# A change to a kernel

A Trainium2 kernel in raw Bass for eight cores. Each change is traced through the code before it is run; then its result is given, and at the end why.

## The inputs

From the reference program:

~~~python
D_MODEL = 2048
BATCH = 1
SEQ = 8192
DEPTH = 1
PLE_DIM = 256
CONV_A_WIDTH = 1024
CONV_A_K = 3
CONF_WIDTH = 1024
CONF_K = 31
D_FF = -(-8 * D_MODEL // (3 * 256)) * 256
EPS = 1e-6
LN_EPS = 1e-5
IN_SPLIT_SIZES = (
    CONV_A_WIDTH,
    CONV_A_WIDTH,
    CONV_A_WIDTH,
    CONF_WIDTH,
    CONF_WIDTH,
    D_MODEL,
    D_MODEL,
)
IN_COLS = sum(IN_SPLIT_SIZES)
def setup_inputs(seed: int = 0) -> dict:
    key = jax.random.key(seed)
    ks = jax.random.split(key, 24)
    f32 = jnp.float32
    L = DEPTH
    def nrm(k, shape, scale):
        return jax.random.normal(k, shape, f32) * scale
    def gain(k, shape):
        return 1.0 + 0.02 * jax.random.normal(k, shape, f32)
    return {
        "x": jax.random.normal(ks[0], (BATCH, SEQ, D_MODEL), f32),
        "p": jax.random.normal(ks[1], (DEPTH, BATCH, SEQ, PLE_DIM), f32),
        "g_mix": gain(ks[2], (L, D_MODEL)),
        "w_in": nrm(ks[3], (L, D_MODEL, IN_COLS), D_MODEL ** -0.5),
        "conv_a_w": nrm(ks[4], (L, CONV_A_K, CONV_A_WIDTH), CONV_A_K ** -0.5),
        "w_out_a": nrm(ks[5], (L, CONV_A_WIDTH, D_MODEL), CONV_A_WIDTH ** -0.5),
        "b_glu": nrm(ks[6], (L, 2 * CONF_WIDTH), 0.02),
        "conf_dw_w": nrm(ks[7], (L, CONF_K, CONF_WIDTH), CONF_K ** -0.5),
        "conf_dw_b": nrm(ks[8], (L, CONF_WIDTH), 0.02),
        "conf_ln_g": gain(ks[9], (L, CONF_WIDTH)),
        "conf_ln_b": nrm(ks[10], (L, CONF_WIDTH), 0.02),
        "w_pw_b": nrm(ks[11], (L, CONF_WIDTH, D_MODEL), CONF_WIDTH ** -0.5),
        "b_pw_b": nrm(ks[12], (L, D_MODEL), 0.02),
        "w_o": nrm(ks[13], (L, D_MODEL, D_MODEL), D_MODEL ** -0.5),
        "g_ffn": gain(ks[14], (L, D_MODEL)),
        "w_gate": nrm(ks[15], (L, D_MODEL, D_FF), D_MODEL ** -0.5),
        "w_up": nrm(ks[16], (L, D_MODEL, D_FF), D_MODEL ** -0.5),
        "w_down": nrm(ks[17], (L, D_FF, D_MODEL), D_FF ** -0.5),
        "g_ple": gain(ks[18], (L, D_MODEL)),
        "w_ple_gate": nrm(ks[19], (L, D_MODEL, D_MODEL), D_MODEL ** -0.5),
        "w_ple_proj": nrm(ks[20], (L, PLE_DIM, D_MODEL), PLE_DIM ** -0.5),
        "g_final": gain(ks[21], (D_MODEL,)),
    }
~~~

## The kernel

This version passes the check below. Parts that the changes do not touch are left out, as marked.

~~~python
import numpy as np
import concourse.bass as bass
import concourse.mybir as mybir
from concourse.bass_utils import run_bass_kernel_spmd
F32 = mybir.dt.float32
BF16 = mybir.dt.bfloat16
AF = mybir.ActivationFunctionType
ALU = mybir.AluOpType
NCORES = 8
D = 2048
SEQ = 8192
T = SEQ // NCORES
HALO = 32
TE = T + HALO
KC = D // 128
CW = 1024
NJ = CW // 128
DFF = 5632
NF = DFF // 128
PLE = 256
EPS = 1e-6
LN_EPS = 1e-5
NP = 4
TP = TE // NP
HP = HALO // NP
TQ = T // NP
SLOT = 2048
NBASE = 10
NRING = 18
BLOCKS = [4, 8, 8, 8, 8, 8]
BLK0 = [sum(BLOCKS[:b]) for b in range(len(BLOCKS))]
LASTB = len(BLOCKS) - 1
# ... lines 33 to 57 left out
PLAN = _plan()
PIDX = {nm: i for i, nm in enumerate(PLAN)}
NLOAD = len(PLAN)
NPRE = PIDX[("fg", 0)]
WTOT = NLOAD * SLOT
CBASE = {"ah": 0, "ab": 8, "ac": 16, "gv": 24, "gg": 32, "ga": 40, "gb": 56}
def _kc(w):
    k, c = w.shape
    return w.reshape(k // 128, 128, c).transpose(1, 0, 2).reshape(128, -1)
# ... lines 67 to 93 left out
P_BV, P_BG, P_CA, P_DWB, P_LNG, P_LNB, P_BPW, P_G = 0, 8, 16, 40, 72, 104, 136, 152
P_HM = P_G + 64
NPRM = P_HM + HALO
def _fm(v, n):
    return np.asarray(v, np.float32).reshape(n, 128).T
def _ph(v):
    return np.tile(np.asarray(v, np.float32).reshape(CW // 32, 32).T, (NP, 1))
def _prep_prm(conv_a_w, b_glu, conf_dw_b, conf_ln_g, conf_ln_b, b_pw_b, gains):
    prm = np.zeros((128, NPRM), np.float32)
    prm[:, P_BV:P_BV + 8] = _fm(b_glu[:CW], 8)
    prm[:, P_BG:P_BG + 8] = _fm(b_glu[CW:], 8)
    prm[:, P_CA:P_CA + 24] = conv_a_w.reshape(3, 8, 128).transpose(2, 1, 0).reshape(128, 24)
    prm[:, P_DWB:P_DWB + 32] = _ph(conf_dw_b)
    prm[:, P_LNG:P_LNG + 32] = _ph(conf_ln_g)
    prm[:, P_LNB:P_LNB + 32] = _ph(conf_ln_b)
    prm[:, P_BPW:P_BPW + 16] = _fm(b_pw_b, 16)
    for n in range(4):
        prm[:, P_G + 16 * n:P_G + 16 * n + 16] = _fm(gains[n], 16)
    return prm
DS = list(range(-8, 1))
ND = len(DS)
def _prep_taps(conf_dw_w):
    w = np.asarray(conf_dw_w, np.float32).reshape(31, CW // 32, 32)
    tab = np.zeros((NP, 32, CW // 32, ND, NP), np.float32)
    for di, d in enumerate(DS):
        for p in range(NP):
            for q in range(NP):
                k = 30 + 4 * d + p - q
                if 0 <= k <= 30:
                    tab[p, :, :, di, q] = w[k].T
    return tab.reshape(128, -1)
# ... lines 125 to 145 left out
REL = _last_uses()
def _slots():
    at, prev, holder = [], [], {}
    for i in range(NLOAD):
        if i < NPRE:
            s = i % NBASE
        else:
            q = (i - NPRE) % NRING
            s = (NPRE + q) % NBASE if q < NBASE else q
        at.append(s)
        prev.append(holder.get(s, -1 if s >= NBASE else None))
        holder[s] = i
    return at, prev
SLOT_OF, PREV = _slots()
USES = {}
for _i in range(NLOAD):
    USES[_i] = sum(1 for _q in range(_i + 1) if SLOT_OF[_q] == SLOT_OF[_i])
TG = [(0, 384), (384, 384), (768, 256)]
def build():
    nc = bass.Bass("TRN2", target_bir_lowering=False)
    x_d = nc.dram_tensor("x_ph", [128, NP, KC, TP], F32, kind="ExternalInput").ap()
    xr_d = nc.dram_tensor("x_res", [128, KC, T], F32, kind="ExternalInput").ap()
    p_d = nc.dram_tensor("p_c", [128, 2, T], F32, kind="ExternalInput").ap()
    w_d = nc.dram_tensor("wflat", [128, WTOT], F32, kind="ExternalInput").ap()
    tab_d = nc.dram_tensor("taps", [128, 32 * ND * NP], F32, kind="ExternalInput").ap()
    prm_d = nc.dram_tensor("prm", [128, NPRM], F32, kind="ExternalInput").ap()
    out_d = nc.dram_tensor("out", [128, KC, T], F32, kind="ExternalOutput").ap()
    NB4 = 53200
    big = nc.alloc_sbuf_tensor("big", [128, NB4], F32)
    def reg(off, nbytes, dt=F32):
        assert off % 4 == 0 and nbytes % 4 == 0 and (off + nbytes) <= NB4 * 4, (off, nbytes)
        v = big[:, off // 4:(off + nbytes) // 4]
        return v.bitcast(BF16) if dt == BF16 else v
    O_NT, O_YA, O_VP, O_M, O_P = 40960, 74752, 91136, 123904, 156672
    O_S = O_P + 10944
# ... lines 181 to 188 left out
    hT = reg(O_NT, 65536).rearrange("p (k t) -> p k t", k=16)
    hgA = reg(O_NT + 65536, 16384, BF16).rearrange("p (k t) -> p k t", k=8)
    hgB = reg(O_S, 16384, BF16).rearrange("p (k t) -> p k t", k=8)
    def hg(c):
        return hgA[:, c, :] if c < 8 else hgB[:, c - 8, :]
    prm = reg(O_P, NPRM * 4)
# ... lines 195 to 198 left out
    rb = reg(O_P + 6720, 4096)
# ... lines 200 to 210 left out
    NDG = len(dg)
# ... lines 212 to 240 left out
    pgs = [reg(O_S + 24576 + 2048 * i, 2048) for i in range(2)]
    psg = [reg(O_S + 28672 + 2048 * i, 2048) for i in range(2)]
    ptp = sr
    sqp = [reg(O_S + 16384 + 2048 * i, 2048) for i in range(2)]
    accp = reg(O_S + 20480, 4096)
    bank = [nc.alloc_psum_tensor(f"bank{i}", [128, 512], F32) for i in range(8)]
    sem = nc.alloc_semaphore
# ... lines 248 to 263 left out
                                                        sem("l_inv"), sem("l_nm"))
    z_mul, z_add, z_v = sem("z_mul"), sem("z_add"), sem("z_v")
    ga_dve, gb_dve = sem("ga_dve"), sem("gb_dve")
    ga_full, ga_act, ya_full, ya_dve = sem("ga_full"), sem("ga_act"), sem("ya_full"), sem("ya_dve")
    gb_full, gb_act, yb_full, yb_dve, s_m = sem("gb_full"), sem("gb_act"), sem("yb_full"), sem("yb_dve"), sem("s_m")
    o_full, o_dve, o_hg, o_sq, o_acc = sem("o_full"), sem("o_dve"), sem("o_hg"), sem("o_sq"), sem("o_acc")
    n_ss, n_std, n_inv = sem("n_ss"), sem("n_std"), sem("n_inv")
    fg_full, fg_dve, f_sl, f_sr, fu_full, fu_dve = (sem("fg_full"), sem("fg_dve"), sem("f_sl"), sem("f_sr"), sem("fu_full"),
                                                    sem("fu_dve"))
    fd_full, fd_dve, d_hg, d_sq, d_acc = sem("fd_full"), sem("fd_dve"), sem("d_hg"), sem("d_sq"), sem("d_acc")
    pg_full, pg_dve, pg_act, pp_full, pp_dve, p_h = (sem("pg_full"), sem("pg_dve"), sem("pg_act"), sem("pp_full"), sem("pp_dve"),
                                                     sem("p_h"))
    p_gn, p_sq2, y_pool = sem("p_gn"), sem("p_sq2"), sem("y_pool")
    p_sq, p_acc, y_ss, y_std, y_inv, y_out = sem("p_sq"), sem("p_acc"), sem("y_ss"), sem("y_std"), sem("y_inv"), sem("y_out")
    def loaded(nm):
        i = PIDX[nm]
        return d_w[SLOT_OF[i]], 16 * USES[i]
    def wt(nm, k):
        return slots[SLOT_OF[PIDX[nm]]].rearrange("p (k c) -> p k c", k=k)
    order = [(0, 0), (0, 1), (1, 0), (1, 1), (0, 2), (1, 2), (2, 0), (2, 1), (2, 2), (0, 3), (1, 3), (2, 3)]
    order += [(j, h) for j in range(3, NJ) for h in range(NP)]
    def nb(j, h):
        return order.index((j, h))
    def released(i):
        kind, k = PLAN[i]
# ... lines 289 to 317 left out
    def down(b):
        n = 16 // BLOCKS[b]
        if b == LASTB:
            return [(c, tt) for tt in range(2) for c in range(16)]
        return [(n * q + s, tt) for q in range(16 // n) for tt in range(2) for s in range(n)]
    def mm(e, out, pairs):
        r = None
        n = len(pairs)
        for i, (l, rh) in enumerate(pairs):
            r = e.matmul(out, lhsT=l, rhs=rh, start=(i == 0), stop=(i == n - 1))
        return r
    half = [slice(0, 512), slice(512, 1024)]
    main = slice(HP, TP)
    def xh(kc, tt):
        return xg[:, kc, 2 * tt:2 * tt + 2, main]
    def rh(tt):
        return rq[:, 2 * tt:2 * tt + 2, main]
    def v2(ap):
        return ap.rearrange("p (q t) -> p q t", q=2)
    A3 = [(slice(0, 2), main, 0, 512), (slice(2, 3), slice(HP - 1, TP), 512, TQ + 1), (slice(3, 4), slice(HP - 1, TP), 513 + TQ, TQ + 1)]
    def tensor_program(e):
        e.wait_ge(s_cst, 1)
        def gg(j, h):
            n = nb(j, h)
            if h == 0:
                e.wait_ge(*loaded(("gg", j)))
            if n >= 3:
                e.wait_ge(gg_dve, n - 2)
            w = wt(("gg", j), 16)
            for kc in range(16):
                if j == 0:
                    e.wait_ge(x_g, 16 * h + kc + 1)
                r = e.matmul(bank[n % 3][:, 0:TP], lhsT=w[:, kc, :], rhs=xg[:, kc, h, :], start=(kc == 0), stop=(kc == 15))
            r.then_inc(gg_full, 1)
        def gv(j, h):
            n = nb(j, h)
            if h == 0:
                e.wait_ge(*loaded(("gv", j)))
            if n >= 3:
                e.wait_ge(gv_dve, n - 2)
            w = wt(("gv", j), 16)
            mm(e, bank[3 + n % 3][:, 0:TP], [(w[:, kc, :], xg[:, kc, h, :]) for kc in range(16)]).then_inc(gv_full, 1)
        def xsum(h):
            e.wait_ge(x_add, 3 * h + 3)
            if h >= 2:
                e.wait_ge(x_std, h - 1)
            mm(e, bank[6 + h % 2][:, 0:TP], [(ones, xacc[h % 2][:, k, :]) for k in range(4)]).then_inc(x_ss, 1)
        def conv_b(j):
            e.wait_ge(d_up[j % 4], 256 * (j // 4 + 1))
            for g in range(4):
                i = 4 * j + g
                e.wait_ge(s_diag, i + 1)
                if j and g % 2 == 0:
                    e.wait_ge(cv_act, 4 * (j - 1) + g + 2)
                w = dg[i % NDG]
                r = mm(e, bank[6 + g // 2][:, TQ * (g % 2):TQ * (g % 2 + 1)],
                       [(w[:, di, :], up[:, j % 4, g, HP + d:HP + d + TQ]) for di, d in enumerate(DS)])
                if g % 2:
                    r.then_inc(cv_full, 1)
# ... lines 377 to 407 left out
        def sums():
            e.wait_ge(v_s1, 10)
            e.wait_ge(v_s2, 10)
            mm(e, bank[6][:, 0:TQ], [(bones, s1[:, 0:TQ])])
            mm(e, bank[7][:, 0:TQ], [(bones, s2[:, 0:TQ])]).then_inc(l_full, 1)
# ... lines 413 to 446 left out
        for c in range(KC):
# ... lines 448 to 463 left out
            for tt in range(2):
                if c:
                    e.wait_ge(gb_dve, 2 * (c - 1) + tt + 1)
                mm(e, bank[4 + tt][:, :], [(w[:, kc, :], xh(kc, tt)) for kc in range(16)]).then_inc(gb_full, 1)
            e.wait_ge(*loaded(("yb", c // 2)))
            w = wt(("yb", c // 2), 16)
# ... lines 470 to 472 left out
            for tt in range(2):
                if c:
                    e.wait_ge(yb_dve, 2 * (c - 1) + tt + 1)
                mm(e, bank[6 + tt][:, :], [(w[:, 8 * (c % 2) + k, :], vT[:, k, half[tt]]) for k in range(8)]).then_inc(yb_full, 1)
        e.wait_ge(ga_dve, 32)
        e.wait_ge(ya_dve, 32)
# ... lines 479 to 495 left out
        for b, nblock in enumerate(BLOCKS):
            for f in range(BLK0[b], BLK0[b] + nblock):
                for tt in range(2):
# ... lines 499 to 511 left out
                    if i == 0:
                        for s in range(2):
                            e.wait_ge(o_acc, 31 + s)
                            e.matmul(bank[6 + s][:, :], lhsT=ones, rhs=acco[:, half[s]], start=True, stop=True).then_inc(n_ss, 1)
                    if tt == 0:
                        e.wait_ge(*loaded(("fu", f)))
                    if i >= 2:
                        e.wait_ge(fu_dve, i - 1)
                    w = wt(("fu", f), 16)
                    mm(e, bank[2 + tt][:, :], [(w[:, kc, :], hg(kc)[:, half[tt]]) for kc in range(16)]).then_inc(fu_full, 1)
            if b == 0:
                e.wait_ge(n_std, 2)
            n = 16 // nblock
            for gi, (c, tt) in enumerate(down(b)):
# ... lines 526 to 535 left out
                   ).then_inc(fd_full, 1)
                if b == LASTB and gi == 20:
                    e.wait_ge(fg_dve, 2 * NF)
                    e.wait_ge(d_acc, 16)
                    e.matmul(bank[0][:, :], lhsT=ones, rhs=accd[:, half[0]], start=True, stop=True).then_inc(n_ss, 1)
        e.wait_ge(fd_dve, 32 * len(BLOCKS))
        g = 0
        for tg, (t0, tn) in enumerate(TG):
            ts = slice(t0, t0 + tn)
            for c in range(KC):
                if tg == 0:
                    e.wait_ge(*loaded(("pg", c)))
                if g >= 3:
                    e.wait_ge(pg_dve, g - 2)
                w = wt(("pg", c), 16)
                for kc in range(16):
                    if g == 0 and kc == 0:
                        e.wait_ge(d_hg, 16)
                    if tg == 1 and c == 0 and kc == 0:
                        e.wait_ge(d_hg, 32)
                    r = e.matmul(bank[1 + g % 3][:, 0:tn], lhsT=w[:, kc, :], rhs=hg(kc)[:, ts], start=(kc == 0), stop=(kc == 15))
                r.then_inc(pg_full, 1)
                if tg == 0 and c % 8 == 0:
                    e.wait_ge(*loaded(("pp", c // 8)))
                if g == 0:
                    e.wait_ge(d_p, 16)
                if g >= 3:
                    e.wait_ge(pp_dve, g - 2)
                w = wt(("pp", c // 8), 16)
                mm(e, bank[4 + g % 3][:, 0:tn], [(w[:, 2 * (c % 8) + k, :], pT[:, k, ts]) for k in range(2)]).then_inc(pp_full, 1)
                if g == 1:
                    e.wait_ge(d_acc, 32)
                    e.matmul(bank[7][:, :], lhsT=ones, rhs=accd[:, half[1]], start=True, stop=True).then_inc(n_ss, 1)
                if tg and c == 2:
                    q0, qn = TG[tg - 1]
                    e.wait_ge(p_acc, 16 * tg)
                    e.wait_ge(n_std, 4)
                    if tg == 2:
                        e.wait_ge(y_std, 1)
                    e.matmul(bank[0][:, 0:qn], lhsT=ones, rhs=accp[:, q0:q0 + qn], start=True, stop=True).then_inc(y_ss, 1)
                g += 1
        q0, qn = TG[2]
        e.wait_ge(p_acc, 46)
        e.matmul(bank[7][:, 0:qn], lhsT=ones, rhs=accp[:, q0:q0 + qn], start=True, stop=False)
        e.wait_ge(p_sq, 47)
        e.matmul(bank[7][:, 0:qn], lhsT=ones, rhs=sqp[0][:, 0:qn], start=False, stop=False)
        e.wait_ge(p_sq2, 1)
        e.matmul(bank[7][:, 0:qn], lhsT=ones, rhs=sqp[1][:, 0:qn], start=False, stop=True).then_inc(y_ss, 1)
    def gpsimd_program(e):
        e.dma_start(out=slots[0], in_=w_d[:, 0:SLOT]).then_inc(d_w[0], 16)
        e.memset(ones, 1.0)
        e.memset(epsr, EPS)
# ... lines 588 to 599 left out
        def load():
            i = at[0]
            at[0] = i + 1
            if PREV[i] == -1:
                e.wait_ge(o_full, 32)
            elif PREV[i] is not None:
                e.wait_ge(*released(PREV[i]))
            e.dma_start(out=slots[SLOT_OF[i]], in_=w_d[:, i * SLOT:(i + 1) * SLOT]).then_inc(d_w[SLOT_OF[i]], 16)
        def loads_after(nm):
            while at[0] < NLOAD:
                p = PREV[at[0]]
                if p == -1:
                    if REL[nm] < REL[("o", KC - 1)]:
                        return
                elif p is not None and REL[PLAN[p]] > REL[nm]:
                    return
                load()
# ... lines 617 to 630 left out
        def diag(i):
            if i >= NDG:
                q = i - NDG
                e.wait_ge(cv_full, 2 * (q // 4) + q % 4 // 2 + 1)
            e.tensor_tensor(out=dg[i % NDG].rearrange("p d (q c) -> p (d q) c", q=NP), in0=mk3,
                            in1=tab[:, i, :].unsqueeze(2).to_broadcast([128, ND * NP, 32]), op=ALU.mult).then_inc(s_diag, 1)
        e.wait_ge(s_idn, 1)
        e.wait_ge(d_tab, 16)
# ... lines 639 to 649 left out
        for j in range(NJ):
# ... lines 651 to 659 left out
            else:
                e.wait_ge(v_s1, j)
                e.tensor_tensor(out=s1, in0=s1, in1=vj, op=ALU.add).then_inc(v_s1, 1)
                e.wait_ge(v_s2, j)
                e.tensor_tensor(out=s2, in0=s2, in1=vsq[j % 2], op=ALU.add).then_inc(v_s2, 1)
        loads_after(("gv", 7))
        for i, n in ((0, 512), (1, 256)):
            e.wait_ge(v_s1, NJ + i)
            e.tensor_tensor(out=s1[:, 0:n], in0=s1[:, 0:n], in1=s1[:, n:2 * n], op=ALU.add).then_inc(v_s1, 1)
            e.wait_ge(v_s2, NJ + i)
            e.tensor_tensor(out=s2[:, 0:n], in0=s2[:, 0:n], in1=s2[:, n:2 * n], op=ALU.add).then_inc(v_s2, 1)
        def zmul(j):
            if j == 0:
                e.wait_ge(l_inv, 1)
            if j >= 2:
                e.wait_ge(z_v, 4 * (j - 1))
            e.tensor_tensor(out=zb[j % 2], in0=vpre[:, j, :, :], in1=lrs.unsqueeze(1).to_broadcast([128, 4, TQ]),
                            op=ALU.mult).then_inc(z_mul, 1)
        for j in range(NJ):
            if 3 <= j < 7:
# ... lines 680 to 682 left out
        for c in range(KC):
            for tt in range(2):
# ... lines 685 to 687 left out
                if i == 0:
                    for q in range(4):
                        e.wait_ge(d_vt[q], 512)
                    e.wait_ge(l_nm, 1)
                e.tensor_tensor(out=mT[:, c, half[tt]], in0=t1[i % 2], in1=t2[i % 2], op=ALU.add).then_inc(s_m, 1)
            loads_after(("gb", c))
        for c in range(KC):
            for tt in range(2):
                if c:
                    e.wait_ge(o_sq, 2 * c + tt + 1)
                    e.wait_ge(o_acc, 2 * (c - 1) + tt + 1)
                    e.tensor_tensor(out=acco[:, half[tt]], in0=acco[:, half[tt]], in1=sqo[tt], op=ALU.add).then_inc(o_acc, 1)
                else:
                    e.wait_ge(o_sq, tt + 1)
                    e.tensor_copy(out=acco[:, half[tt]], in_=sqo[tt]).then_inc(o_acc, 1)
            loads_after(("o", c))
        e.wait_ge(n_inv, 2)
        for b, nblock in enumerate(BLOCKS):
            for f in range(BLK0[b], BLK0[b] + nblock):
                for tt in range(2):
                    i = 2 * f + tt
                    e.wait_ge(f_sl, i + 1)
                    if i >= 2:
                        e.wait_ge(fu_dve, i - 1)
                    e.tensor_tensor(out=sr[tt], in0=sl[tt], in1=rb[:, half[tt]], op=ALU.mult).then_inc(f_sr, 1)
                loads_after(("fg", f))
            if b < LASTB:
                for q in range(nblock):
                    loads_after(("fd", (b, q)))
        for tt in range(2):
            for c in range(KC):
                i = 16 * tt + c
                e.wait_ge(d_sq, i + 1)
                if c:
                    e.wait_ge(d_acc, i)
                    e.tensor_tensor(out=accd[:, half[tt]], in0=accd[:, half[tt]], in1=sqd[i % 2], op=ALU.add).then_inc(d_acc, 1)
                else:
                    if i == 0:
                        e.wait_ge(f_sr, 2 * NF)
                    e.tensor_copy(out=accd[:, half[tt]], in_=sqd[i % 2]).then_inc(d_acc, 1)
            loads_after(("fu", NF - 1))
            if tt:
                for q in range(8):
                    loads_after(("fd", (LASTB, q)))
        assert at[0] == NLOAD, at
        def last(tg, c):
            q0, qn = TG[tg]
            hs = hT[:, c:c + 2, q0:q0 + qn]
            e.tensor_tensor(out=hs, in0=hs, in1=rb[:, q0:q0 + qn].unsqueeze(1).to_broadcast([128, 2, qn]), op=ALU.mult).then_inc(y_pool, 1)
        g = 0
        for tg, (t0, tn) in enumerate(TG):
            ts = slice(t0, t0 + tn)
            for c in range(KC if tg < 2 else KC - 2):
                e.wait_ge(p_sq, g + 1)
                if c:
                    e.wait_ge(p_acc, g)
                    e.tensor_tensor(out=accp[:, ts], in0=accp[:, ts], in1=sqp[g % 2][:, 0:tn], op=ALU.add).then_inc(p_acc, 1)
                else:
                    e.tensor_copy(out=accp[:, ts], in_=sqp[g % 2][:, 0:tn]).then_inc(p_acc, 1)
                if tg and c in (7, 9, 11):
                    if c == 7:
                        e.wait_ge(y_inv, tg)
                        e.wait_ge(p_gn, 16 * tg)
                    last(tg - 1, c + 3)
                g += 1
        e.wait_ge(y_inv, 3)
        e.wait_ge(p_gn, 48)
        last(2, 12)
        last(2, 14)
    def scalar_program(e):
        e.wait_ge(s_cst, 1)
        e.wait_ge(d_prm, 16)
        def xsquare(h, q):
            e.wait_ge(d_x[h][q], 16)
            if q == 0:
                if h >= 2:
                    e.wait_ge(x_ss, h - 1)
                out = xacc[h % 2]
            else:
                n = 3 * h + q - 1
                if n >= 2:
                    e.wait_ge(x_add, n - 1)
                out = xsq[n % 2]
            e.activation(out=out, in_=xT[:, h, 4 * q:4 * q + 4, :], func=AF.Square).then_inc(x_sq, 1)
        def table(n, func):
            e.activation(out=scr[:, n:n + 1], in_=epsr, func=func)
        def umask(j):
            e.wait_ge(gv_dve, nb(j, NP - 1) + 1)
            e.activation(out=u[:, j % 4, :, 0:HP], in_=u[:, j % 4, :, 0:HP], func=AF.Copy, scale=prm[:, P_HM:P_HM + 1]).then_inc(u_msk, 1)
        def xstd(h):
            e.wait_ge(x_ss, h + 1)
            e.activation(out=rq[:, h, :], in_=bank[6 + h % 2][:, 0:TP], func=AF.Sqrt, bias=epsr, scale=1.0 / D).then_inc(x_std, 1)
        def sig_b(j, h):
            n = nb(j, h)
            e.wait_ge(gg_dve, n + 1)
            if n >= 4:
                e.wait_ge(gv_dve, n - 3)
            e.activation(out=sg[n % 4], in_=gt[n % 2], func=AF.Sigmoid, bias=prm[:, P_BG + j:P_BG + j + 1]).then_inc(gg_act, 1)
        def evict_b(j):
            for g in range(4):
                i = 4 * j + g
                e.wait_ge(cv_full, 2 * j + g // 2 + 1)
                e.activation(out=vpre[:, j, g, :], in_=bank[6 + g // 2][:, TQ * (g % 2):TQ * (g % 2 + 1)], func=AF.Identity,
                             bias=prm[:, P_DWB + i:P_DWB + i + 1]).then_inc(cv_act, 1)
            e.wait_ge(cv_act, 4 * j + 4)
            if j >= 2:
                e.wait_ge(v_s2, j - 1)
            e.activation(out=vsq[j % 2], in_=vpre[:, j, :, :].rearrange("p g t -> p (g t)"), func=AF.Square).then_inc(v_sq, 1)
        for q in range(4):
            xsquare(0, q)
# ... lines 798 to 832 left out
        e.wait_ge(x_inv, 4)
        e.activation(out=rq2, in_=rq, func=AF.Square).then_inc(x_r2, 1)
        e.wait_ge(x_g, 64)
        for j in range(3, NJ):
# ... lines 837 to 843 left out
        def zsilu(j):
            e.wait_ge(z_add, j + 1)
            if j >= 4:
                e.wait_ge(d_vt[j % 4], 256 * (j // 4))
            for g in range(4):
                i = 4 * j + g
                e.activation(out=vq[:, j % 4, g, :], in_=zb[j % 2][:, g, :], func=AF.Silu, bias=prm[:, P_LNB + i:P_LNB + i + 1],
                             scale=prm[:, P_LNG + i:P_LNG + i + 1]).then_inc(z_v, 1)
        evict_b(7)
        e.wait_ge(l_full, 1)
        e.activation(out=lnm, in_=bank[6][:, 0:TQ], func=AF.Copy, scale=1.0 / CW).then_inc(l_mean, 1)
        e.activation(out=lvar, in_=bank[6][:, 0:TQ], func=AF.Square, scale=1.0 / CW).then_inc(l_msq, 1)
        e.wait_ge(l_var, 1)
        e.activation(out=lrs, in_=lvar, func=AF.Sqrt, bias=epsl, scale=1.0).then_inc(l_std, 1)
        for j in range(NJ):
            zsilu(j)
        for c in range(KC):
            for tt in range(2):
                i = 2 * c + tt
                e.wait_ge(ga_dve, i + 1)
                if i >= 2:
                    e.wait_ge(ya_dve, i - 1)
                e.activation(out=sga[tt], in_=tga[tt], func=AF.Sigmoid).then_inc(ga_act, 1)
            for tt in range(2):
                i = 2 * c + tt
                e.wait_ge(gb_dve, i + 1)
                if i >= 2:
                    e.wait_ge(yb_dve, i - 1)
                e.activation(out=sgb[tt], in_=tgb[tt], func=AF.Sigmoid).then_inc(gb_act, 1)
        e.wait_ge(s_m, 32)
        for c in range(KC):
            for tt in range(2):
                n = 2 * c + tt
                e.wait_ge(o_dve, n + 1)
                e.activation(out=hg(c)[:, half[tt]], in_=hT[:, c, half[tt]], func=AF.Copy,
                             scale=prm[:, P_G + 16 + c:P_G + 17 + c]).then_inc(o_hg, 1)
                if c:
                    e.wait_ge(o_acc, n - 1)
                e.activation(out=sqo[tt], in_=hT[:, c, half[tt]], func=AF.Square).then_inc(o_sq, 1)
        for s in range(2):
            e.wait_ge(n_ss, s + 1)
            e.activation(out=rb[:, half[s]], in_=bank[6 + s][:, :], func=AF.Sqrt, bias=epsr, scale=1.0 / D).then_inc(n_std, 1)
        for i in range(2 * NF):
            e.wait_ge(fg_dve, i + 1)
            if i >= 2:
                e.wait_ge(f_sr, i - 1)
            e.activation(out=sl[i % 2], in_=gs[i % 2], func=AF.Silu).then_inc(f_sl, 1)
        e.wait_ge(f_sr, 2 * NF)
        e.wait_ge(fu_full, 2 * NF)
        d0 = 32 * LASTB
        for tt in range(2):
            for c in range(KC):
                i = 16 * tt + c
                e.wait_ge(fd_dve, d0 + i + 1)
                e.activation(out=hg(c)[:, half[tt]], in_=hT[:, c, half[tt]], func=AF.Copy,
                             scale=prm[:, P_G + 32 + c:P_G + 33 + c]).then_inc(d_hg, 1)
                if i >= 2:
                    e.wait_ge(d_acc, i - 1)
                e.activation(out=sqd[i % 2], in_=hT[:, c, half[tt]], func=AF.Square).then_inc(d_sq, 1)
                if tt and c == 6:
                    e.wait_ge(n_ss, 3)
                    e.wait_ge(fu_dve, 2 * NF)
                    e.activation(out=rb[:, half[0]], in_=bank[0][:, :], func=AF.Sqrt, bias=epsr, scale=1.0 / D).then_inc(n_std, 1)
        def psquare(g, c, ts, tn):
            e.wait_ge(p_h, g + 1)
            if g >= 2:
                e.wait_ge(p_acc, g - 1)
            e.activation(out=sqp[g % 2][:, 0:tn], in_=hT[:, c, ts], func=AF.Square).then_inc(p_sq, 1)
        def pgain(g, c, ts, tn):
            if g < 47:
                e.wait_ge(p_sq, g + 1)
            else:
                e.wait_ge(p_sq2, 1)
            e.activation(out=hT[:, c, ts], in_=hT[:, c, ts], func=AF.Copy, scale=prm[:, P_G + 48 + c:P_G + 49 + c]).then_inc(p_gn, 1)
        def ystd(tg):
            q0, qn = TG[tg]
            e.wait_ge(y_ss, tg + 1)
            b = 7 if tg == 2 else 0
            e.activation(out=rb[:, q0:q0 + qn], in_=bank[b][:, 0:qn], func=AF.Sqrt, bias=epsr, scale=1.0 / D).then_inc(y_std, 1)
        groups = [(16 * tg + c, c, slice(t0, t0 + tn), tn) for tg, (t0, tn) in enumerate(TG) for c in range(KC)]
        for tg, (t0, tn) in enumerate(TG):
            for c in range(KC):
                g = 16 * tg + c
                if g == 2:
                    e.wait_ge(n_ss, 4)
                    e.activation(out=rb[:, half[1]], in_=bank[7][:, :], func=AF.Sqrt, bias=epsr, scale=1.0 / D).then_inc(n_std, 1)
                e.wait_ge(pg_dve, g + 1)
                if g >= 2:
                    e.wait_ge(pp_dve, g - 1)
                e.activation(out=psg[g % 2][:, 0:tn], in_=pgs[g % 2][:, 0:tn], func=AF.Sigmoid).then_inc(pg_act, 1)
                if g:
                    psquare(*groups[g - 1])
                if g >= 2 and g < 47:
                    pgain(*groups[g - 2])
                if tg and c == 4:
                    ystd(tg - 1)
        e.activation(out=gl[:, 0:1], in_=epsr, func=AF.Sqrt)
        for g in (45, 46, 47):
            pgain(*groups[g])
        ystd(2)
    def vector_program(e):
        e.wait_ge(s_mask, 5)
        e.tensor_copy(out=mask, in_=maskf).then_inc(s_idn, 1)
        e.wait_ge(d_prm, 16)
        def xgain(h, q):
            e.wait_ge(d_x[h][q], 16)
            for kc in range(4 * q, 4 * q + 4):
                e.tensor_scalar(out=xg[:, kc, h, :], in0=xT[:, h, kc, :], scalar1=prm[:, P_G + kc:P_G + kc + 1], scalar2=None,
                                op0=ALU.mult).then_inc(x_g, 1)
        def xadd(h, q):
            n = 3 * h + q - 1
            e.wait_ge(x_sq, 4 * h + q + 1)
            if q > 1:
                e.wait_ge(x_add, n)
            e.tensor_tensor(out=xacc[h % 2], in0=xacc[h % 2], in1=xsq[n % 2], op=ALU.add).then_inc(x_add, 1)
        def xinv(h):
            e.wait_ge(x_std, h + 1)
            e.reciprocal(out=rq[:, h, :], in_=rq[:, h, :]).then_inc(x_inv, 1)
            e.wait_ge(x_inv, h + 1)
        def gate_b(j, h):
            n = nb(j, h)
            e.wait_ge(gg_full, n + 1)
            if n >= 2:
                e.wait_ge(gg_act, n - 1)
            e.tensor_tensor(out=gt[n % 2], in0=bank[n % 3][:, 0:TP], in1=rq[:, h, :], op=ALU.mult).then_inc(gg_dve, 1)
        def glu(j, h):
            n = nb(j, h)
            e.wait_ge(gv_full, n + 1)
            pv = bank[3 + n % 3][:, 0:TP]
            e.tensor_tensor(out=pv, in0=pv, in1=rq[:, h, :], op=ALU.mult).then_inc(gv_t, 1)
            e.wait_ge(gv_t, n + 1)
            e.wait_ge(gg_act, n + 1)
            if j >= 4:
                e.wait_ge(d_up[j % 4], 256 * (j // 4))
            e.scalar_tensor_tensor(out=u[:, j % 4, h, :], in0=pv, scalar=prm[:, P_BV + j:P_BV + j + 1], in1=sg[n % 4],
                                   op0=ALU.add, op1=ALU.mult).then_inc(gv_dve, 1)
        def xpart(h, q):
            xgain(h, q)
            if q:
                xadd(h, q)
# ... lines 984 to 1024 left out
        def conv_a(j):
            taps = prm[:, P_CA + 3 * j:P_CA + 3 * j + 3]
            e.wait_ge(ac_dve, 5 * j + 5)
            e.tensor_scalar(out=c3, in0=ca[:, 0:T], scalar1=taps[:, 0:1], scalar2=None, op0=ALU.mult).then_inc(c3_tap, 1)
            for k in (1, 2):
                e.wait_ge(c3_tap, 3 * j + k)
                e.scalar_tensor_tensor(out=c3, in0=ca[:, TQ * k:TQ * k + T], scalar=taps[:, k:k + 1], in1=c3,
                                       op0=ALU.mult, op1=ALU.add).then_inc(c3_tap, 1)
            e.wait_ge(c3_tap, 3 * j + 3)
            e.wait_ge(ab_dve, 2 * j + 2)
            e.tensor_tensor(out=yaT[:, j, :], in0=c3, in1=ab, op=ALU.mult).then_inc(c3_dve, 1)
        def zadd(j):
            e.wait_ge(z_mul, j + 1)
            e.tensor_tensor(out=zb[j % 2], in0=zb[j % 2], in1=lnm.unsqueeze(1).to_broadcast([128, 4, TQ]), op=ALU.add).then_inc(z_add, 1)
# ... lines 1039 to 1041 left out
        for j in range(NJ):
# ... lines 1043 to 1067 left out
            for tt in range(2):
                e.wait_ge(ab_full, 2 * j + tt + 1)
                if j:
                    e.wait_ge(c3_dve, j)
                e.tensor_tensor(out=v2(ab[:, half[tt]]), in0=v2(bank[6 + tt][:, :]), in1=rh(tt), op=ALU.mult).then_inc(ab_dve, 1)
            conv_a(j)
            if j == 1:
# ... lines 1075 to 1077 left out
            if j == 2:
                e.wait_ge(l_std, 1)
                e.reciprocal(out=lrs, in_=lrs).then_inc(l_inv, 1)
                e.wait_ge(l_inv, 1)
                e.wait_ge(l_mean, 1)
                e.scalar_tensor_tensor(out=lnm, in0=lnm, scalar=-1.0, in1=lrs, op0=ALU.mult, op1=ALU.mult).then_inc(l_nm, 1)
                e.wait_ge(l_nm, 1)
            if 3 <= j < 7:
# ... lines 1086 to 1088 left out
        for c in range(KC):
            for tt in range(2):
                i = 2 * c + tt
                e.wait_ge(ga_full, i + 1)
                if i >= 2:
                    e.wait_ge(ga_act, i - 1)
                e.tensor_tensor(out=v2(tga[tt]), in0=v2(bank[tt][:, :]), in1=rh(tt), op=ALU.mult).then_inc(ga_dve, 1)
            for tt in range(2):
                i = 2 * c + tt
                e.wait_ge(ya_full, i + 1)
                e.wait_ge(ga_act, i + 1)
                if i >= 2:
                    e.wait_ge(s_m, i - 1)
                e.tensor_tensor(out=t1[tt], in0=bank[2 + tt][:, :], in1=sga[tt], op=ALU.mult).then_inc(ya_dve, 1)
            for tt in range(2):
                i = 2 * c + tt
                e.wait_ge(gb_full, i + 1)
                if i >= 2:
                    e.wait_ge(gb_act, i - 1)
                e.tensor_tensor(out=v2(tgb[tt]), in0=v2(bank[4 + tt][:, :]), in1=rh(tt), op=ALU.mult).then_inc(gb_dve, 1)
            for tt in range(2):
                i = 2 * c + tt
                e.wait_ge(yb_full, i + 1)
                e.wait_ge(gb_act, i + 1)
                e.scalar_tensor_tensor(out=t2[tt], in0=bank[6 + tt][:, :], scalar=prm[:, P_BPW + c:P_BPW + c + 1], in1=sgb[tt],
                                       op0=ALU.add, op1=ALU.mult).then_inc(yb_dve, 1)
        for c in range(KC):
            e.wait_ge(d_xr[c % 3], 16 * (c // 3 + 1))
            for tt in range(2):
                n = 2 * c + tt
                e.wait_ge(o_full, n + 1)
                e.tensor_tensor(out=hT[:, c, half[tt]], in0=xst[c % 3][:, half[tt]], in1=bank[n % 6][:, :], op=ALU.add).then_inc(o_dve, 1)
        for s in range(2):
            e.wait_ge(n_std, s + 1)
            e.reciprocal(out=rb[:, half[s]], in_=rb[:, half[s]]).then_inc(n_inv, 1)
        e.wait_ge(n_inv, 2)
        for b, nblock in enumerate(BLOCKS):
            for f in range(BLK0[b], BLK0[b] + nblock):
                for tt in range(2):
                    i = 2 * f + tt
                    e.wait_ge(fg_full, i + 1)
                    if i >= 2:
                        e.wait_ge(f_sl, i - 1)
                    e.tensor_tensor(out=gs[tt], in0=bank[tt][:, :], in1=rb[:, half[tt]], op=ALU.mult).then_inc(fg_dve, 1)
                    e.wait_ge(fu_full, i + 1)
                    e.wait_ge(f_sr, i + 1)
                    e.tensor_tensor(out=fT[:, f - BLK0[b], half[tt]], in0=bank[2 + tt][:, :], in1=sr[tt], op=ALU.mult).then_inc(fu_dve, 1)
            for gi, (c, tt) in enumerate(down(b)):
                g = 32 * b + gi
                hs = hT[:, c, half[tt]]
                e.wait_ge(fd_full, g + 1)
                if g == 0:
                    e.wait_ge(o_dve, 32)
                elif gi == 0:
                    e.wait_ge(fd_dve, 32 * b)
                e.tensor_tensor(out=hs, in0=hs, in1=bank[4 + g % 4][:, :], op=ALU.add).then_inc(fd_dve, 1)
                if b == LASTB and gi == 24:
                    e.wait_ge(n_std, 3)
                    e.reciprocal(out=rb[:, half[0]], in_=rb[:, half[0]]).then_inc(n_inv, 1)
        def add_ple(g, c, ts, tn):
            e.wait_ge(pp_full, g + 1)
            e.wait_ge(pg_act, g + 1)
            e.tensor_tensor(out=ptp[g % 2][:, 0:tn], in0=bank[4 + g % 3][:, 0:tn], in1=psg[g % 2][:, 0:tn], op=ALU.mult).then_inc(pp_dve, 1)
            e.wait_ge(pp_dve, g + 1)
            e.tensor_tensor(out=hT[:, c, ts], in0=hT[:, c, ts], in1=ptp[g % 2][:, 0:tn], op=ALU.add).then_inc(p_h, 1)
        def last(tg, c, n):
            q0, qn = TG[tg]
            hs = hT[:, c:c + n, q0:q0 + qn]
            e.tensor_tensor(out=hs, in0=hs, in1=rb[:, q0:q0 + qn].unsqueeze(1).to_broadcast([128, n, qn]), op=ALU.mult).then_inc(y_out, 1)
        def yinv(tg):
            q0, qn = TG[tg]
            e.wait_ge(y_std, tg + 1)
            e.reciprocal(out=rb[:, q0:q0 + qn], in_=rb[:, q0:q0 + qn]).then_inc(y_inv, 1)
            e.wait_ge(y_inv, tg + 1)
            e.wait_ge(p_gn, 16 * (tg + 1))
        e.wait_ge(n_inv, 3)
        e.wait_ge(d_sq, 32)
        g = 0
        prev = None
        for tg, (t0, tn) in enumerate(TG):
            ts = slice(t0, t0 + tn)
            for c in range(KC):
                e.wait_ge(pg_full, g + 1)
                if g >= 2:
                    e.wait_ge(pg_act, g - 1)
                e.tensor_tensor(out=pgs[g % 2][:, 0:tn], in0=bank[1 + g % 3][:, 0:tn], in1=rb[:, ts], op=ALU.mult).then_inc(pg_dve, 1)
                if prev:
                    add_ple(*prev)
                prev = (g, c, ts, tn)
                if g in (3, 6):
                    e.wait_ge(n_std, 4)
                    rp = rb[:, 512 + 256 * (g // 6):768 + 256 * (g // 6)]
                    e.reciprocal(out=rp, in_=rp).then_inc(n_inv, 1)
                    e.wait_ge(n_inv, 4 + g // 6)
                if tg and c == 5:
                    yinv(tg - 1)
                if tg and c >= 6 and c < 11:
                    last(tg - 1, 2 * (c - 6), 2)
                g += 1
        add_ple(*prev)
        g, c, ts, tn = prev
        e.wait_ge(p_h, 48)
        e.wait_ge(p_acc, 46)
        e.tensor_tensor(out=sqp[1][:, 0:tn], in0=hT[:, c, ts], in1=hT[:, c, ts], op=ALU.mult).then_inc(p_sq2, 1)
        yinv(2)
        last(2, 0, 4)
        last(2, 4, 4)
        last(2, 8, 2)
        last(2, 10, 2)
    def sync_program(e):
        e.dma_start(out=prm, in_=prm_d).then_inc(d_prm, 16)
        for h in range(NP):
            for q in range(4):
                e.dma_start(out=xT[:, h, 4 * q:4 * q + 4, :], in_=x_d[:, h, 4 * q:4 * q + 4, :]).then_inc(d_x[h][q], 16)
        e.dma_start(out=tab, in_=tab_d.rearrange("p (g e) -> p g e", g=32)).then_inc(d_tab, 16)
        e.wait_ge(x_ss, 4)
        for j in range(NJ):
            e.wait_ge(u_msk, j + 1)
            if j >= 4:
# ... lines 1208 to 1214 left out
                for g in range(4):
                    e.dma_start(out=vTq[32 * g:32 * g + 32, j, q, :], in_=vq[32 * q:32 * q + 32, j % 4, g, :]).then_inc(d_vt[j % 4], 16)
        e.wait_ge(ah_dve, 24)
        for c in range(KC):
            if c >= 3:
                e.wait_ge(o_dve, 2 * (c - 2))
            e.dma_start(out=xst[c % 3], in_=xr_d[:, c, :]).then_inc(d_xr[c % 3], 16)
        def out(c, n, tg):
            t0, tn = TG[tg]
            e.dma_start(out=out_d[:, c:c + n, t0:t0 + tn], in_=hT[:, c:c + n, t0:t0 + tn]).then_inc(d_out, 16)
        for tg in range(2):
            for c in range(0, KC, 4):
                e.wait_ge(y_out, 5 * tg + min(c // 2 + 2, 5))
                if c >= 8:
                    e.wait_ge(y_pool, 3 * tg + (1, 3)[c // 4 - 2])
                out(c, 4, tg)
        e.wait_ge(y_out, 11)
        out(0, 4, 2)
        e.wait_ge(y_pool, 7)
        out(12, 2, 2)
        e.wait_ge(y_out, 12)
        out(4, 4, 2)
        e.wait_ge(y_out, 13)
        out(8, 2, 2)
        e.wait_ge(y_pool, 8)
        out(14, 2, 2)
        e.wait_ge(y_out, 14)
        out(10, 2, 2)
        e.wait_ge(d_out, 16 * 14)
    with nc.Block() as block:
        block.tensor(tensor_program)
        block.scalar(scalar_program)
        block.vector(vector_program)
        block.gpsimd(gpsimd_program)
        block.sync(sync_program)
    return nc
_NC_CACHE = {}
def _get_nc():
    if 0 not in _NC_CACHE:
        _NC_CACHE[0] = build()
    return _NC_CACHE[0]
# ... lines 1256 to 1263 left out
    prm = _prep_prm(f(conv_a_w)[0], f(b_glu)[0], f(conf_dw_b)[0], f(conf_ln_g)[0], f(conf_ln_b)[0], f(b_pw_b)[0],
                    [f(g_mix)[0], f(g_ffn)[0], f(g_ple)[0], f(g_final)])
# ... lines 1266 to 1280 left out
def _core_out(o):
    return np.asarray(o, np.float32).reshape(128, KC, NP, TQ).transpose(3, 2, 1, 0).reshape(T, D)
def kernel(**inputs):
    in_maps = _prep_inputs(**inputs)
    nc = _get_nc()
    res = run_bass_kernel_spmd(nc, in_maps, core_ids=list(range(NCORES)))
    out = np.concatenate([_core_out(r["out"]) for r in res.results], axis=0)
    return out.reshape(1, SEQ, D)
~~~

## The check

Each version is built for the chip and then run in the instruction-level simulator with its race detector on. The run must end, and the outputs must be finite and agree with the reference within bounds. A version can fail by a data race, a semaphore race, a deadlock, NaN or inf, wrong values, a read of memory that it has not written, or a refusal by the build. The simulator fills memory that was never written with NaN and refuses most reads of bytes that still belong to an earlier tile. The race detector takes semaphore waits and drains, with what follows from them, as order. Queue order serves between TensorE's matmuls and transposes, except in the row-tile case below; on another engine it does not order a compute instruction's write after an earlier compute instruction's read, whatever the distance. It also counts as data races, when nothing orders them, two engines on one PSUM bank and 32-partition quadrant, reads included; two matmuls from different row tiles of one tiling mode into one bank and quadrant; and two Pool instructions in which different Q7 cores both read or both write the same 16 partitions, the cores being counted from each operand's start partition. A wait on an engine's compute instruction covers its earlier compute instructions. Most reads of SBUF or PSUM bytes last written under another tensor's name are refused, padding included.

## Change 1, to the kernel above

~~~diff
--- before.py
+++ after.py
@@ -273,7 +273,7 @@
     fd_full, fd_dve, d_hg, d_sq, d_acc = sem("fd_full"), sem("fd_dve"), sem("d_hg"), sem("d_sq"), sem("d_acc")
     pg_full, pg_dve, pg_act, pp_full, pp_dve, p_h = (sem("pg_full"), sem("pg_dve"), sem("pg_act"), sem("pp_full"), sem("pp_dve"),
                                                      sem("p_h"))
-    p_gn, p_sq2, y_pool = sem("p_gn"), sem("p_sq2"), sem("y_pool")
+    p_gn, p_sq2, p_hn, y_pool, y_cp = sem("p_gn"), sem("p_sq2"), sem("p_hn"), sem("y_pool"), sem("y_cp")
     p_sq, p_acc, y_ss, y_std, y_inv, y_out = sem("p_sq"), sem("p_acc"), sem("y_ss"), sem("y_std"), sem("y_inv"), sem("y_out")
     def loaded(nm):
         i = PIDX[nm]
@@ -545,7 +545,9 @@
             for c in range(KC):
                 if tg == 0:
                     e.wait_ge(*loaded(("pg", c)))
-                if g >= 3:
+                if g >= 35:
+                    e.wait_ge(pg_act, g - 2)
+                elif g >= 3:
                     e.wait_ge(pg_dve, g - 2)
                 w = wt(("pg", c), 16)
                 for kc in range(16):
@@ -553,6 +555,8 @@
                         e.wait_ge(d_hg, 16)
                     if tg == 1 and c == 0 and kc == 0:
                         e.wait_ge(d_hg, 32)
+                    if tg == 2 and c == 0:
+                        e.wait_ge(p_hn, kc + 1)
                     r = e.matmul(bank[1 + g % 3][:, 0:tn], lhsT=w[:, kc, :], rhs=hg(kc)[:, ts], start=(kc == 0), stop=(kc == 15))
                 r.then_inc(pg_full, 1)
                 if tg == 0 and c % 8 == 0:
@@ -560,7 +564,7 @@
                 if g == 0:
                     e.wait_ge(d_p, 16)
                 if g >= 3:
-                    e.wait_ge(pp_dve, g - 2)
+                    e.wait_ge(p_h, g - 2)
                 w = wt(("pp", c // 8), 16)
                 mm(e, bank[4 + g % 3][:, 0:tn], [(w[:, 2 * (c % 8) + k, :], pT[:, k, ts]) for k in range(2)]).then_inc(pp_full, 1)
                 if g == 1:
@@ -572,6 +576,7 @@
                     e.wait_ge(n_std, 4)
                     if tg == 2:
                         e.wait_ge(y_std, 1)
+                        e.wait_ge(y_out, 8)
                     e.matmul(bank[0][:, 0:qn], lhsT=ones, rhs=accp[:, q0:q0 + qn], start=True, stop=True).then_inc(y_ss, 1)
                 g += 1
         q0, qn = TG[2]
@@ -730,10 +735,6 @@
                 for q in range(8):
                     loads_after(("fd", (LASTB, q)))
         assert at[0] == NLOAD, at
-        def last(tg, c):
-            q0, qn = TG[tg]
-            hs = hT[:, c:c + 2, q0:q0 + qn]
-            e.tensor_tensor(out=hs, in0=hs, in1=rb[:, q0:q0 + qn].unsqueeze(1).to_broadcast([128, 2, qn]), op=ALU.mult).then_inc(y_pool, 1)
         g = 0
         for tg, (t0, tn) in enumerate(TG):
             ts = slice(t0, t0 + tn)
@@ -744,16 +745,12 @@
                     e.tensor_tensor(out=accp[:, ts], in0=accp[:, ts], in1=sqp[g % 2][:, 0:tn], op=ALU.add).then_inc(p_acc, 1)
                 else:
                     e.tensor_copy(out=accp[:, ts], in_=sqp[g % 2][:, 0:tn]).then_inc(p_acc, 1)
-                if tg and c in (7, 9, 11):
-                    if c == 7:
-                        e.wait_ge(y_inv, tg)
-                        e.wait_ge(p_gn, 16 * tg)
-                    last(tg - 1, c + 3)
                 g += 1
-        e.wait_ge(y_inv, 3)
-        e.wait_ge(p_gn, 48)
-        last(2, 12)
-        last(2, 14)
+        q0, qn = TG[2]
+        e.wait_ge(y_out, 17)
+        for c in (12, 14):
+            hs = hT[:, c:c + 2, q0:q0 + qn]
+            e.tensor_tensor(out=hs, in0=hs, in1=rb[:, q0:q0 + qn].unsqueeze(1).to_broadcast([128, 2, qn]), op=ALU.mult).then_inc(y_pool, 1)
     def scalar_program(e):
         e.wait_ge(s_cst, 1)
         e.wait_ge(d_prm, 16)
@@ -895,7 +892,8 @@
             for c in range(KC):
                 i = 16 * tt + c
                 e.wait_ge(fd_dve, d0 + i + 1)
-                e.activation(out=hg(c)[:, half[tt]], in_=hT[:, c, half[tt]], func=AF.Copy,
+                gt_ = slice(512 * tt, TG[2][0]) if tt else half[0]
+                e.activation(out=hg(c)[:, gt_], in_=hT[:, c, gt_], func=AF.Copy,
                              scale=prm[:, P_G + 32 + c:P_G + 33 + c]).then_inc(d_hg, 1)
                 if i >= 2:
                     e.wait_ge(d_acc, i - 1)
@@ -927,10 +925,14 @@
                 if g == 2:
                     e.wait_ge(n_ss, 4)
                     e.activation(out=rb[:, half[1]], in_=bank[7][:, :], func=AF.Sqrt, bias=epsr, scale=1.0 / D).then_inc(n_std, 1)
-                e.wait_ge(pg_dve, g + 1)
                 if g >= 2:
                     e.wait_ge(pp_dve, g - 1)
-                e.activation(out=psg[g % 2][:, 0:tn], in_=pgs[g % 2][:, 0:tn], func=AF.Sigmoid).then_inc(pg_act, 1)
+                if tg < 2:
+                    e.wait_ge(pg_dve, g + 1)
+                    e.activation(out=psg[g % 2][:, 0:tn], in_=pgs[g % 2][:, 0:tn], func=AF.Sigmoid).then_inc(pg_act, 1)
+                else:
+                    e.wait_ge(pg_full, g + 1)
+                    e.activation(out=psg[g % 2][:, 0:tn], in_=bank[1 + g % 3][:, 0:tn], func=AF.Sigmoid).then_inc(pg_act, 1)
                 if g:
                     psquare(*groups[g - 1])
                 if g >= 2 and g < 47:
@@ -941,6 +943,9 @@
         for g in (45, 46, 47):
             pgain(*groups[g])
         ystd(2)
+        q0, qn = TG[2]
+        e.wait_ge(y_inv, 3)
+        e.activation(out=bank[7][:, 0:qn], in_=rb[:, q0:q0 + qn], func=AF.Copy, scale=1.0).then_inc(y_cp, 1)
     def vector_program(e):
         e.wait_ge(s_mask, 5)
         e.tensor_copy(out=mask, in_=maskf).then_inc(s_idn, 1)
@@ -1146,21 +1151,27 @@
                     e.wait_ge(n_std, 3)
                     e.reciprocal(out=rb[:, half[0]], in_=rb[:, half[0]]).then_inc(n_inv, 1)
         def add_ple(g, c, ts, tn):
+            pp = bank[4 + g % 3][:, 0:tn]
             e.wait_ge(pp_full, g + 1)
             e.wait_ge(pg_act, g + 1)
-            e.tensor_tensor(out=ptp[g % 2][:, 0:tn], in0=bank[4 + g % 3][:, 0:tn], in1=psg[g % 2][:, 0:tn], op=ALU.mult).then_inc(pp_dve, 1)
+            e.tensor_tensor(out=pp, in0=pp, in1=psg[g % 2][:, 0:tn], op=ALU.mult).then_inc(pp_dve, 1)
             e.wait_ge(pp_dve, g + 1)
-            e.tensor_tensor(out=hT[:, c, ts], in0=hT[:, c, ts], in1=ptp[g % 2][:, 0:tn], op=ALU.add).then_inc(p_h, 1)
+            e.tensor_tensor(out=hT[:, c, ts], in0=hT[:, c, ts], in1=pp, op=ALU.add).then_inc(p_h, 1)
         def last(tg, c, n):
             q0, qn = TG[tg]
             hs = hT[:, c:c + n, q0:q0 + qn]
-            e.tensor_tensor(out=hs, in0=hs, in1=rb[:, q0:q0 + qn].unsqueeze(1).to_broadcast([128, n, qn]), op=ALU.mult).then_inc(y_out, 1)
+            r = bank[0][:, 0:qn] if tg < 2 else bank[7][:, 0:qn] if c else rb[:, q0:q0 + qn]
+            e.tensor_tensor(out=hs, in0=hs, in1=r.unsqueeze(1).to_broadcast([128, n, qn]), op=ALU.mult).then_inc(y_out, 1)
         def yinv(tg):
             q0, qn = TG[tg]
             e.wait_ge(y_std, tg + 1)
-            e.reciprocal(out=rb[:, q0:q0 + qn], in_=rb[:, q0:q0 + qn]).then_inc(y_inv, 1)
+            e.reciprocal(out=bank[0][:, 0:qn] if tg < 2 else rb[:, q0:q0 + qn], in_=rb[:, q0:q0 + qn]).then_inc(y_inv, 1)
             e.wait_ge(y_inv, tg + 1)
             e.wait_ge(p_gn, 16 * (tg + 1))
+        def hnorm(c):
+            t0, tn = TG[2]
+            e.scalar_tensor_tensor(out=hg(c)[:, t0:t0 + tn], in0=hT[:, c, t0:t0 + tn], scalar=prm[:, P_G + 32 + c:P_G + 33 + c],
+                                   in1=rb[:, t0:t0 + tn], op0=ALU.mult, op1=ALU.mult).then_inc(p_hn, 1)
         e.wait_ge(n_inv, 3)
         e.wait_ge(d_sq, 32)
         g = 0
@@ -1168,10 +1179,16 @@
         for tg, (t0, tn) in enumerate(TG):
             ts = slice(t0, t0 + tn)
             for c in range(KC):
-                e.wait_ge(pg_full, g + 1)
-                if g >= 2:
-                    e.wait_ge(pg_act, g - 1)
-                e.tensor_tensor(out=pgs[g % 2][:, 0:tn], in0=bank[1 + g % 3][:, 0:tn], in1=rb[:, ts], op=ALU.mult).then_inc(pg_dve, 1)
+                if tg < 2:
+                    e.wait_ge(pg_full, g + 1)
+                    if g >= 2:
+                        e.wait_ge(pg_act, g - 1)
+                    e.tensor_tensor(out=pgs[g % 2][:, 0:tn], in0=bank[1 + g % 3][:, 0:tn], in1=rb[:, ts], op=ALU.mult).then_inc(pg_dve, 1)
+                if 8 <= g < 16:
+                    hnorm(g - 8)
+                if 16 <= g < 20:
+                    hnorm(2 * g - 24)
+                    hnorm(2 * g - 23)
                 if prev:
                     add_ple(*prev)
                 prev = (g, c, ts, tn)
@@ -1182,7 +1199,7 @@
                     e.wait_ge(n_inv, 4 + g // 6)
                 if tg and c == 5:
                     yinv(tg - 1)
-                if tg and c >= 6 and c < 11:
+                if tg and c >= 6 and c < 14:
                     last(tg - 1, 2 * (c - 6), 2)
                 g += 1
         add_ple(*prev)
@@ -1192,6 +1209,7 @@
         e.tensor_tensor(out=sqp[1][:, 0:tn], in0=hT[:, c, ts], in1=hT[:, c, ts], op=ALU.mult).then_inc(p_sq2, 1)
         yinv(2)
         last(2, 0, 4)
+        e.wait_ge(y_cp, 1)
         last(2, 4, 4)
         last(2, 8, 2)
         last(2, 10, 2)
@@ -1224,21 +1242,19 @@
             e.dma_start(out=out_d[:, c:c + n, t0:t0 + tn], in_=hT[:, c:c + n, t0:t0 + tn]).then_inc(d_out, 16)
         for tg in range(2):
             for c in range(0, KC, 4):
-                e.wait_ge(y_out, 5 * tg + min(c // 2 + 2, 5))
-                if c >= 8:
-                    e.wait_ge(y_pool, 3 * tg + (1, 3)[c // 4 - 2])
+                e.wait_ge(y_out, 8 * tg + c // 2 + 2)
                 out(c, 4, tg)
-        e.wait_ge(y_out, 11)
+        e.wait_ge(y_out, 17)
         out(0, 4, 2)
-        e.wait_ge(y_pool, 7)
+        e.wait_ge(y_out, 18)
+        out(4, 4, 2)
+        e.wait_ge(y_pool, 1)
         out(12, 2, 2)
-        e.wait_ge(y_out, 12)
-        out(4, 4, 2)
-        e.wait_ge(y_out, 13)
+        e.wait_ge(y_out, 19)
         out(8, 2, 2)
-        e.wait_ge(y_pool, 8)
+        e.wait_ge(y_pool, 2)
         out(14, 2, 2)
-        e.wait_ge(y_out, 14)
+        e.wait_ge(y_out, 20)
         out(10, 2, 2)
         e.wait_ge(d_out, 16 * 14)
     with nc.Block() as block:
~~~

### Trace

1. Diff walk.
- Semaphores: `p_hn` and `y_cp` are new.
- Tensor: the reuse wait for banks 1-3 becomes `pg_act` from g=35. A `p_hn` wait is added at tg 2, c 0. The wait for banks 4-6 becomes `p_h`. The bank 0 sum at tg 2 also waits `y_out, 8`.
- Pool: six `last` calls become two, behind `y_out, 17`.
- Scalar: `hg` half 1 is written only for columns 512:768. In tg 2 the sigmoid reads bank 1+g%3. At the end `rb` is copied to bank 7.
- Vector: the PLE product stays in bank 4+g%3. `yinv` writes bank 0 for tg<2. `last` reads bank 0, bank 7 or `rb`. `hnorm` is new. The gate multiply exists only for tg<2. There are eight `last` calls per group and a `y_cp` wait.
- Sync: new output thresholds.

2. Does `hnorm` cover all columns in order? At g=8..15 it handles c=0..7. At g=16, 2g-24=8, so it handles 8 and 9; at 17 it handles 10, 11; at 18, 12, 13; at 19, 14, 15. That is sixteen increments with `p_hn` = c+1, so the tensor's `p_hn, kc+1` names the right chunk. Later c of tg 2 follow in the TensorE queue. Columns 768:1024 come from `hnorm` and 512:768 from scalar (`slice(512, 768)`). tg 1 reads 384:768, still behind `d_hg, 32`. No column is stale.

3. Are the inputs of `hnorm` ready? `rb[:, 768:1024]` is inverted at g=6, where rp = 768:1024, and `e.wait_ge(n_inv, 5)` follows: two early, one at gi 24, one at g=3, one at g=6. The first `hnorm` is at g=8. `hT` was last written by the vector's own `fd_dve` adds; `d_sq, 32` comes from scalar after `fd_dve`, which makes those complete. The old readers of `hg` are the FFN matmuls; scalar waited `fu_full, 2*NF` before any `d_sq`, so they are complete. The scalar's older `hg` writes precede `d_sq` too.

4. `hnorm(c)` reads `hT[:, c, 768:1024]` and `add_ple(32+c)` later writes it on the same engine. Queue order is not enough there. `add_ple(32)` waits `pp_full, 33`; that matmul follows group 32's gate matmuls behind `p_hn` up to 16. All sixteen `hnorm` are then finished. The write is ordered by the tensor's chain, for c=0 and for every later c.

5. Banks 1-3. g=32 waits `pg_dve, 30`: group 29 used bank 1+29%3=3, the same as group 32. g=34 waits `pg_dve, 32`, exactly the last count now issued. g=35 waits `pg_act, 33`, which is scalar's read of group 32 in bank 3. g=47 waits `pg_act, 45`, group 44, bank 3. Scalar reads after `pg_full, g+1`, and no vector read of those banks remains in tg 2. In tg 2 scalar writes `psg[g%2]` after `pp_dve, g-1`, whose product read the same buffer for group g-2. `pgs` is not used there, so dropping `pg_dve` from tg 2 leaves nothing uncovered.

6. Banks 4-6. The product writes bank 4+g%3 in place, `pp_dve, g+1` is awaited, and the add reads it. Tensor reuse at g waits `p_h, g-2`, that is, the add of group g-3 in the same bank. Can this cycle? At g=3, `p_h` 1 needs vector iteration 1, which needs `pg_full` 2 and `pp_full` 1, already issued. At g=40, `p_h` 38 needs iteration 38, which in tg 2 needs `pp_full` 38 and `pg_act` 38; iteration 37 holds `yinv(1)`, which needs `y_ss` 2 from tensor g=34. All lie earlier. The operands are fp32 with a single PSUM tensor input, as the Trainium skill's PSUM page requires for VectorE.

7. Bank 0. Tensor writes it at g=18 after `n_std, 4`, past the `n_std` 3 read of the earlier sum. Scalar reads it and raises `y_std` 1; `yinv(0)` waits that, writes the reciprocal to bank 0 and waits `y_inv, 1`. The eight `last(0, ...)` read it at g=22..29. Tensor's next write at g=34 waits `y_std, 1` and `y_out, 8`, so scalar and vector have both left. `yinv(1)` overwriting bank 0 follows `y_std` 2, which follows that matmul, which follows `y_out` 8: the vector's own write-after-read is covered. At g=29 nothing depends on tensor g=34, so no deadlock. After the second matmul, `last(1, ...)` runs at g=38..45 and nothing else writes bank 0.

8. `rb` under the new scheme: columns 0:768 keep the standard deviation, and only bank 0 holds the inverse. Does a later reader want `rb` itself? `last` for tg<2 takes `bank[0]`; the gate multiply of tg 1 reads 384:768 before `ystd(1)` writes them, through `p_h` 32, `p_sq`, `p_acc` 32 and `y_ss` 2. `ystd(2)` writes 768:1024 after `p_sq2`, which lies behind every `hnorm`. Pool's old reads of `rb` in the middle are gone.

9. Bank 7 tail. Tensor's three matmuls end with `y_ss` 3; scalar's `ystd(2)` reads the bank into `rb`. Scalar then waits `y_inv, 3` and writes bank 7. Its own earlier read is finished, because the vector waited `y_std, 3` before the third `y_inv`. `last(2, 0, 4)` has c=0 and reads `rb` only, so the vector is not on bank 7 during the copy. `y_cp, 1` closes the copy before `last(2, 4, 4)`. TensorE has no later instruction. An fp32 ScalarE write to PSUM is legal.

10. Pool. Removed waits: `y_inv, tg`, `p_gn, 16*tg`, `y_inv, 3` and `p_gn, 48`. The first two went with their `last` calls. The final pair is replaced by `y_out, 17`. The count is 8+8+1, so 17 is `last(2, 0, 4)`, issued after `yinv(2)` waited `y_inv` 3 and `p_gn` 48. Pool's chunks 12-15 are thus gained already. The vector's remaining chunks are 4-11, disjoint. Scalar and Pool both only read `rb`.

11. Sync. tg 0 thresholds are 2, 4, 6, 8 and tg 1 are 10, 12, 14, 16; each `last` covers two chunks, so chunk c+3 is done at c//2+2. The tail is 17 (0-3), 18 (4-7), `y_pool` 1 (12-13), 19 (8-9), `y_pool` 2 (14-15), 20 (10-11). There are 8+6=14 DMAs, matching `16 * 14`. In-place scaling follows `p_gn` in every `yinv`.

12. Values: sigmoid(W·(h·g·r)) equals sigmoid(r·(W·h·g)) since r is per column; only the bf16 rounding moves. Two extra semaphores are small growth; the total is partly in left-out lines and is not guessed at. `_last_uses`, `_plan` and `released` concern weight slots, and no weight-loading line changes.

13. Weighing: no fault was found. The riskiest new access is the vector's use of bank 0 between tensor sums, closed by `e.wait_ge(y_out, 8)`. Next is `hnorm` reading `hT` ahead of `add_ple`, closed by `p_hn, kc+1` through `pp_full`. The forecast is that the version should pass, with leftover doubt in unseen lines.

Verdict before the run: it passes the check (chance of passing: 91 in 100).

### Result

The version passed the check. It also gave the right result on a Trainium2 chip.

## Why change 1 passed

A near version failed with a data race:

~~~text
PsumBankConflict: PSUM bank conflict (core 0): DVE READ(bank7) and the earlier Activation READ(bank7) both use PSUM bank 7, partitions 0-31, and nothing orders them: the earlier instruction is Activation instruction #576 and engine DVE is only synchronized with Activation instructions through #575.
Prior Instruction I-12295 : ACT Activation out=[dt.float32@big_set+41616:[[53200, 128], [1, 256]]] in=[dt.float32@bank7_set:[[512, 128], [1, 256]], 0, 1, 0] func=ActivationFunctionType.Copy  update:S[y_cp]++1
[cut]
~~~

From that version to this one:

~~~diff
--- before.py
+++ after.py
@@ -577,4 +577,5 @@
                     if tg == 2:
                         e.wait_ge(y_std, 1)
+                        e.wait_ge(y_out, 8)
                     e.matmul(bank[0][:, 0:qn], lhsT=ones, rhs=accp[:, q0:q0 + qn], start=True, stop=True).then_inc(y_ss, 1)
                 g += 1
@@ -747,6 +748,5 @@
                 g += 1
         q0, qn = TG[2]
-        e.wait_ge(y_cp, 1)
-        e.wait_ge(p_gn, 48)
+        e.wait_ge(y_out, 17)
         for c in (12, 14):
             hs = hT[:, c:c + 2, q0:q0 + qn]
@@ -946,5 +946,5 @@
         q0, qn = TG[2]
         e.wait_ge(y_inv, 3)
-        e.activation(out=rb[:, q0:q0 + qn], in_=bank[7][:, 0:qn], func=AF.Copy, scale=1.0).then_inc(y_cp, 1)
+        e.activation(out=bank[7][:, 0:qn], in_=rb[:, q0:q0 + qn], func=AF.Copy, scale=1.0).then_inc(y_cp, 1)
     def vector_program(e):
         e.wait_ge(s_mask, 5)
@@ -1158,14 +1158,13 @@
             e.wait_ge(pp_dve, g + 1)
             e.tensor_tensor(out=hT[:, c, ts], in0=hT[:, c, ts], in1=pp, op=ALU.add).then_inc(p_h, 1)
-        def ybank(tg):
-            return bank[7 if tg == 2 else 0]
         def last(tg, c, n):
             q0, qn = TG[tg]
             hs = hT[:, c:c + n, q0:q0 + qn]
-            e.tensor_tensor(out=hs, in0=hs, in1=ybank(tg)[:, 0:qn].unsqueeze(1).to_broadcast([128, n, qn]), op=ALU.mult).then_inc(y_out, 1)
+            r = bank[0][:, 0:qn] if tg < 2 else bank[7][:, 0:qn] if c else rb[:, q0:q0 + qn]
+            e.tensor_tensor(out=hs, in0=hs, in1=r.unsqueeze(1).to_broadcast([128, n, qn]), op=ALU.mult).then_inc(y_out, 1)
         def yinv(tg):
             q0, qn = TG[tg]
             e.wait_ge(y_std, tg + 1)
-            e.reciprocal(out=ybank(tg)[:, 0:qn], in_=rb[:, q0:q0 + qn]).then_inc(y_inv, 1)
+            e.reciprocal(out=bank[0][:, 0:qn] if tg < 2 else rb[:, q0:q0 + qn], in_=rb[:, q0:q0 + qn]).then_inc(y_inv, 1)
             e.wait_ge(y_inv, tg + 1)
             e.wait_ge(p_gn, 16 * (tg + 1))
@@ -1211,4 +1210,5 @@
         yinv(2)
         last(2, 0, 4)
+        e.wait_ge(y_cp, 1)
         last(2, 4, 4)
         last(2, 8, 2)
~~~

The tail could most easily have broken on bank 7. After `y_inv` 3, both ScalarE's copy and VectorE's `last` calls may run.

In the near version the reciprocal went into bank 7. ScalarE copied it out to `rb` while VectorE scaled from the same bank, and nothing ordered the two. The message names the Copy with input `bank7_set` and output at word 41616, which is `rb[:, 768:1024]` (40848 + 768), and a DVE read of bank7. The DVE instruction is not named; likely it is `last(2, 0, 4)`. VectorE was ordered only through Activation #575.

The deciding rule is that two engines may not be on one bank and quadrant at once, reads included. The message applies it, and the Trainium skill's PSUM page says a ScalarE read with a VectorE read raises the collision error on trn2.

Here the reciprocal stays in `rb`, and the copy runs the other way, into bank 7. `last(2, 0, 4)` takes `rb` because c is 0, so VectorE is off the bank during the copy. `e.wait_ge(y_cp, 1)` then stands before `last(2, 4, 4)`, the first VectorE read of bank 7 in the tail. ScalarE's earlier read in `ystd(2)` is finished before `y_inv` 3, through `y_std` 3.

The trace in hindsight. The forecast was right. Step 9 decided it: it follows bank 7 from `ystd(2)` through the copy, keeps `last(2, 0, 4)` off the bank, likely the pair that failed in the near version, and closes the overlap with the later calls by `y_cp, 1`. Step 13 ranked bank 0 above it.

Step 1 is false at "six `last` calls become two": Pool made eight, three in tg 1, three in tg 2 and two at the end, as the old `y_pool, 8` wait shows. Its "eight `last` calls per group" holds for the first two groups only; the third has four.

The pass and the chip run settle the stated doubt about unseen lines for this version. Step 12 left the semaphore total to left-out lines and set the weight-slot helpers aside because no weight-loading line changes.

To carry over. When a result is copied between PSUM and SBUF so that another engine can use it, check that no second engine reads or writes that bank and quadrant during the copy, reads included. Look for a wait that covers the copy, such as one on its own semaphore, before another engine's next access to the bank.
